# A change to a kernel

A Trainium2 kernel in raw Bass. Each change is traced through the code before it is run; then its result is given, and at the end why.

## The inputs

From the reference program:

~~~python
D_MODEL = 1024
BATCH = 1
SEQ = 512
DEPTH = 1
CTX_LEN = 256
GRID_W = 64
D_MIX = D_MODEL
D_CONV = D_MIX // 2
D_RWKV = D_MIX - D_CONV
RWKV_HEAD = 64
RWKV_HEADS = D_RWKV // RWKV_HEAD
W_LORA = 64
A_LORA = 64
G_LORA = 128
N_DIR = 2
D_FF = ((8 * D_MODEL // 3 + 127) // 128) * 128
PROJ = 3 * D_CONV + 3 * D_RWKV + W_LORA + A_LORA + G_LORA
RMS_EPS = 1e-6
GN_EPS = 64e-5
DECAY_SCALE = math.exp(-0.5)
MIX_WIDTH = D_MODEL
HG_HEADS = 4
HG_DK = 128
HG_DV = 128
HG_KEY_WIDTH = HG_HEADS * HG_DK
HG_VAL_WIDTH = HG_HEADS * HG_DV
HG_CHUNK = 64
ATT_HEADS = 8
ATT_KV_HEADS = 2
ATT_GROUP = ATT_HEADS // ATT_KV_HEADS
ATT_HD = 64
ATT_Q_WIDTH = ATT_HEADS * ATT_HD
ATT_KV_WIDTH = ATT_KV_HEADS * ATT_HD
WINDOW = 128
ATT_BLOCK = 128
HG_COLS = 2 * HG_KEY_WIDTH + 2 * HG_VAL_WIDTH
ATT_COLS = ATT_Q_WIDTH + 2 * ATT_KV_WIDTH
IN_COLS = HG_COLS + ATT_COLS
D_FF_2 = 2816
CONV_W = 3
EPS = 1e-6
_drawn_inputs = setup_inputs
def setup_inputs(seed=0):
    out = dict(first_inputs(seed))
    for name, value in second_inputs(seed + 1).items():
        if name != "x":
            out[name + "_2"] = value
    return out
def setup_inputs(seed=0):
    import zlib
    import numpy as np
    out = dict(_drawn_inputs(seed))
    spreads = {}
    factors = {'ctx': 3.706,
     'c_ctx': 8.0,
     'rw_w_up': 3.573,
     'rw_k_k': 8.0,
     'rw_k_a': 5.677,
     'rw_ln_g': 3.886,
     'rw_ln_b': 8.0,
     'ffn_conv_b': 8.0,
     'b_attn_2': 3.978,
     'hg_norm_w_2': 5.973,
     'sinks_2': 8.0,
     'norm_ffn_w_2': 3.902,
     'conv_b_2': 5.795,
     'final_norm_w_2': 2.865}
    for name, (base, spread) in spreads.items():
        noise = np.random.default_rng([zlib.crc32(name.encode()), seed]).standard_normal(out[name].shape)
        drawn = base * np.exp(spread * noise) if base else spread * noise
        out[name] = __import__('jax').numpy.asarray(drawn.astype(out[name].dtype))
    for name, factor in factors.items():
        out[name] = (out[name] * factor).astype(out[name].dtype)
    return out
~~~

## The kernel

This version passes the check below. Parts that the changes do not touch are left out, as marked.

~~~python
from contextlib import ExitStack
import numpy as np
import concourse.bass as bass
from concourse import mybir
F32 = mybir.dt.float32
F32R = mybir.dt.float32r
U32 = mybir.dt.uint32
ALU = mybir.AluOpType
ACT = mybir.ActivationFunctionType
AX = mybir.AxisListType
P = 128
D = 1024
KB = D // P
TX = 512
TC = 256
# ... lines 16 to 19 left out
GRID_W = 64
GRID_H = TX // GRID_W
# ... lines 22 to 33 left out
NQ = 8
# ... lines 35 to 78 left out
        before, upto = (t < s, t <= s) if d == 0 else (t > s, t >= s)
# ... lines 80 to 97 left out
STAGES = (("ADA1", 8, 1), ("W_IN", 8, 2), ("W_INB", 1, 3), ("W_INC", 4, 4), ("ADA2", 16, 1), ("W_OUT", 4, 2),
# ... lines 99 to 101 left out
for _name, _slots, _per in STAGES:
    SLOT[_name] = _g
    for _ in range(_slots):
# ... lines 105 to 108 left out
PIECE, FREED = {}, []
_n = 0
for _name, _slots, _per in STAGES:
    PIECE[_name] = _n
    for _ in range(_slots):
        if _name not in WHOLE:
            _n += 1 if _name.startswith("DOWN") else 2
            FREED.append(("w_lo", _n))
        else:
            FREED.append(("product", DONE[len(FREED)]))
def in_pairs(eng, n, body, peel=False):
    first = 0
    if peel:
        body(0, 0)
        body(0, 1)
        first = 1
    with eng.Fori(first, n // 2) as i:
        body(i, 0)
        body(i, 1)
    if n % 2:
        body(n // 2, 0)
def two_blocks(nc, xT, ctxT, vec, con, band, w8, w11, lora, gup, outT):
    with ExitStack() as ctx:
# ... lines 132 to 137 left out
        banks = [ctx.enter_context(nc.psum_tensor(f"bank{b}", [P, 512], F32)) for b in range(8)]
# ... lines 139 to 142 left out
        mod = sb("mod", [P, 6 * KB, 2])
        gains = sb("gains", [P, 3, KB])
# ... lines 145 to 147 left out
        rstd_c = sb("rstd_c", [P, TC])
# ... lines 149 to 158 left out
        hf_lo = overlay("hf_lo", at_h, F32R, KB, TX)
        hf_hi = overlay("hf_hi", at_h + KB * TX, F32R, KB, TX)
        at_w = at_h + 2 * KB * TX
        w_up = [overlay(f"w_up{c}", at_w + c * 2 * KB * P, F32R, 2, KB, P) for c in range(2)]
# ... lines 163 to 165 left out
        w_down = [overlay(f"w_down{c}", a, F32R, 2, HALF, P) for c, a in enumerate((at_ffn + n_ffn, at_w))]
        def low_high(name, at, at_high, n, t):
            lo = overlay(f"{name}_lo", at, F32R, n, t)
            return overlay(f"{name}_hi", at_high, F32R, n, t), lo
        def pieces(name, *at):
            return [overlay(f"{name}{c}", a, F32R, 2, KB, P) for c, a in enumerate(at)]
# ... lines 172 to 175 left out
        hc_ = low_high("hc", at_n + KB * TX, at_s + KB * TX, KB, TC)
# ... lines 177 to 185 left out
        w_of = {"W_IN": w_in, "W_INB": w_in, "W_INC": w_in, "W_OUT": w_out, "UP1": w_up, "W_IN2": w_in2,
                "W_OUT2": w_out2, "UP2": w_up}
        arena = sb("arena", [P, NARENA])
        class Area:
            def __init__(self, at=0, of=None):
                self.at, self.of = at, arena if of is None else of
            def take(self, *shape):
# ... lines 193 to 197 left out
                return a.rearrange(f"p ({names}) -> p {names}",
                                   **{f"d{i}": n for i, n in enumerate(shape)}) if len(shape) > 1 else a
        def vcol(name, *shape):
# ... lines 201 to 205 left out
            return a.rearrange(f"p ({names}) -> p {names}", **{f"d{i}": n for i, n in enumerate(shape)})
        def kcol(name, *shape):
            o, w = CON[name]
            a = k_[:, o:o + w]
            if not shape:
                return a
            names = " ".join(f"d{i}" for i in range(len(shape)))
            return a.rearrange(f"p ({names}) -> p {names}", **{f"d{i}": n for i, n in enumerate(shape)})
        def spread(a, *shape):
            return a.unsqueeze(len(a.shape)).broadcast_to([P, *shape])
        ident, ones, headones = kcol("ident"), kcol("ones"), kcol("headones")
        select = kcol("sel", 2, 2)
        quarters = kcol("sums")
        headpair = headones[:, ::HD]
        maskw, masky1 = kcol("maskw", 2, LEVELS - 1, 32), kcol("masky1", 2, 32)
        masknr, maskkr = kcol("masknr", 2, 2 * L), kcol("maskkr", 2, 2 * L)
        reset = kcol("reset")
        level = k_[:, AT_LEVEL:AT_LEVEL + NLEVEL].rearrange("p (l t) -> p l t", l=HLEV)
        hf_b = Area(at_h + KB * TX).take(KB, TX)
        sq_out2 = Area(0).take(KB, TX)
        acc_out = Area(40100).take(TX)
        acc_down = [Area(at_mix + c * TX).take(TX) for c in range(2)]
        A1 = Area()
        kv = A1.take(9, TT)
        px = A1.take(17, TX)
        kk = A1.take(4, TT)
        y_conv, rT, g_lo = px[:, 0:4], px[:, 12:16], px[:, 16]
        y_sum, bonus = px[:, 4:8], px[:, 8:12]
        kT, vT, lowT = kv[:, 0:4], kv[:, 4:8], kv[:, 8]
# ... lines 235 to 241 stand in the diff
        gates = Area(staged).take(2, 2, NC, NJ, L)
        at_scan = staged + 4 * NC * NJ * L
        kk_sq = Area(9 * TT + 4 * TX).take(NJ, TT)
        at_up = at_scan + 4 * KB * P
        up = Area(at_up).take(2, 2, 4, P)
        rkr = Area(at_up + 16 * P).take(4, TX)
        gup_sb = Area(NARENA - 4 * P).take(4 * P)
        xa = Area(0, x[:, :, :].rearrange("p k t -> p (k t)"))
        v_tok = xa.take(NC, NJ, L)
        ada_row2 = xa.take(2, P)
        stat = xa.take(TT // P, 2 * NJ)
        AS, AV = Area(at_scan), Area(4 * TT)
        class Scan:
            def __init__(self):
                self.S = AS.take(2, NJ, HD)
                self.w6 = AS.take(NJ, L)
                self.Y1 = AS.take(NJ, L)
                self.pe = AS.take(NJ, L + 1)
            def rest(self, d):
                A = AS if d else AV
                self.ktrt = A.take(3, NJ, 2 * L)
                self.nr, self.kr = (A.take(2, NJ, 2 * L) for _ in range(2))
                self.cum = A.take(NJ, L)
                self.bh, self.kh, self.X, self.Y, self.gu = (AS.take(NJ, L) for _ in range(5))
                self.w = AS.take(NJ, 32)
                self.tok = AS.take(2, NJ, L)
# ... lines 268 to 270 left out
        for d, sc in enumerate(scans):
# ... lines 272 to 274 left out
        yst, yc, ysq, y_free, y_free2, y_free3, y_rwkv = (A3.take(4, TX) for _ in range(7))
# ... lines 276 to 278 left out
        pad = [A4.take(GRID_H + 2, GRID_W + 2) for _ in range(2)]
        pad1 = [a.rearrange("p y x -> p (y x)")[:, 0:TX + 2] for a in pad]
        conv = [A4.take(TX) for _ in range(2)]
        silu = [A4.take(TX) for _ in range(2)]
        tap_w = [A4.take(10) for _ in range(2)]
# ... lines 284 to 286 left out
        kz = [A5.take(HC + TX) for _ in range(2)]
# ... lines 288 to 294 left out
        v_ch, k_ch, sT, S2, qe, ec, ke, k_tok2, v_tok2 = (A6.take(NH, HC) for _ in range(9))
        de = [A6.take(NH * HC) for _ in range(2)]
        zz = [A6.take(NH * HC) for _ in range(2)]
# ... lines 298 to 305 left out
        hi, nm, dsk, den, esk = (A6.take(NQ) for _ in range(5))
# ... lines 307 to 309 left out
        sem("product", "taken")
        sem("silu_c", "ada_row", "ada_turned", "mod", "squares", "square_sum", "mean_sq", "root", "root_mm", "sq_acc", "normed")
        sem("w_hi", "w_lo", "h_f", "h_hi", "act_hi", "act_lo")
# ... lines 313 to 327 left out
        class Steps:
            def __init__(self, eng, name):
                self.eng, self.sem, self.n, self.per, self.i = eng, s[name], 0, 0, 0
            def do(self, ins):
                ins.then_inc(self.sem, 1)
# ... lines 333 to 357 left out
        st = rstd_c[:, 0:8]
# ... lines 359 to 365 left out
        def _(sp):
            def load(g, i, src, at, used):
                if used is not None:
                    sp.wait_ge(s[used[0]], used[1])
                if src is w8:
# ... lines 371 to 376 left out
            def load_stage(name, src, at, begun=0):
                g = SLOT[name]
                _, n, per = next(st for st in STAGES if st[0] == name)
                for u in range(begun, min(2, n)):
                    load(g + u, 0, src, at + u, FREED[g + u - 2] if g > FIRST else None)
                if n > 3:
                    with sp.Fori(1, n // 2) as i:
                        for u in range(2):
                            by, n0 = FREED[g + u]
                            step = FREED[g + u + 2][1] - n0
                            load(g + u, i, src, at + u, (by, n0 - step + step * i))
# ... lines 388 to 395 left out
            sp.dma_start(ctx_sb, ctxT).then_inc(s["ctx_in"], 16)
# ... lines 397 to 404 left out
            sp.wait_ge(s["product"], DONE[SLOT["W_IN"] - 1])
# ... lines 406 to 414 left out
            sp.wait_ge(s["normed"], 6 * KB)
# ... lines 416 to 420 left out
            for k in range(0, KB, 2):
                sp.wait_ge(s["normed"], 8 * KB + k + 2)
# ... lines 423 to 425 left out
        def _(pe):
            mm = nc.tensor.matmul
            def ada_rows(w, out):
                for k in range(2):
                    for q in range(4):
                        last = mm(out[32 * q:32 * q + 32, :].rearrange("r (c m) -> r c m", c=2), siluc[:, 2 * q + k, :],
                                  w[:, :, 2 * q + k, :], start=k == 0, stop=k == 1, tile_position=(0, 32 * q))
                last.then_inc(s["product"], 1)
            def ada_sums(g):
                pe.wait_ge(s["ada_row"], g + 1)
                for m in range(2 * g, 2 * g + 2):
                    last = mm(banks[3][:, 2 * m:2 * m + 2], ada_row[:, m // 4, P * (m % 4):P * (m % 4) + P], quarters,
# ... lines 438 to 440 left out
            def sum_squares(sq, bank, t):
                for k in range(KB):
                    pe.wait_ge(s["squares"], norms[0] * KB + k + 1)
                    last = mm(bank[:, 0:t], ones, sq[:, k, :], start=k == 0, stop=k == KB - 1)
                last.then_inc(s["square_sum"], 1)
                norms[0] += 1
            def blocks_summed(sums, src, first, last):
                for b, to in enumerate(sums):
                    ins = mm(to, src[:, P * b:P * b + P], ones[:, 0:1], start=first, stop=last)
                return ins
            def sum_rest(acc, count):
                pe.wait_ge(s["sq_acc"], count)
                blocks_summed(sums_a, acc, True, False)
            def sum_last(sq, count):
                pe.wait_ge(s["squares"], count)
                blocks_summed(sums_a, sq, False, True).then_inc(s["square_sum"], 1)
            def root_spread(bank, at):
                for b in range(4):
                    last = mm(bank[:, P * b:P * b + P], st[:, at + b:at + b + 1].broadcast_to([P, P]), ident, start=True,
                              stop=True)
                last.then_inc(s["root_mm"], 1)
            def of_block(a, k):
                return a[k // 4][:, k % 4, :] if isinstance(a, list) else a[:, k, :]
            def split_product(out, w, n, hi, lo, k0, first, last, when=None):
                for k in range(n):
                    if when is not None:
                        pe.wait_ge(s[when[0]], when[1] + k + 1)
                    for m, (a, b) in enumerate(((0, lo), (1, hi), (0, hi))):
# ... lines 469 to 488 stand in the diff
                    body(0, 0)
                    body(0, 1)
                    body(1, 0)
                    before_last()
                    body(1, 1)
                else:
                    in_pairs(pe, n, body, peel=True)
            def head_sums():
                pe.wait_ge(s["head_sq"], NJ)
                pe.wait_ge(s["taken"], 27)
                for j in range(NJ):
                    for b in range(TT // P):
                        last = mm(banks[7][:, 8 * b + 2 * j:8 * b + 2 * j + 2], kk_sq[:, j, P * b:P * b + P], headpair,
                                  start=True, stop=True)
                last.then_inc(s["head_sum"], 1)
# ... lines 504 to 509 stand in the diff
                            pe.wait_ge(s[("gate_in", "val_free")[c]], 2 * i + used + u - 1)
                        first = isinstance(i, int) and i == 0 and u == 0 and c == 0
                        split_product(banks[2 * u + c][:, :], w_up[c], KB, hf_hi, hf_lo, 0, True, True,
                                      ("normed", normed) if first else None)
                        if isinstance(i, int) and i == 0 and u == 0 and beside:
                            beside[c]()
                in_pairs(pe, FB, body, peel=True)
            def ffn_down(name, taken, used):
                n0 = PIECE[name]
                def tile(i, m):
                    start = isinstance(i, int) and m == 0
                    if start:
                        pe.wait_ge(s["gate_in"], used + FB - 1)
                    else:
                        pe.wait_ge(s["taken"], taken + 2 * i + m - 1)
                    for half in range(2):
                        pe.wait_ge(s["w_lo"], 4 * i + n0 + 2 * m + half + 1)
                        split_product(banks[m][:, :], w_down[half], HALF, act_hi, act_lo, HALF * half,
                                      half == 0, half == 1, ("act_lo", used + HALF * half) if start else None)
                tile(0, 0)
                tile(0, 1)
                with pe.Fori(1, KB // 2) as i:
                    tile(i, 0)
                    tile(i, 1)
            pe.wait_ge(s["con_in"], 16)
            sum_squares(hc, banks[0], TC)
# ... lines 536 to 544 left out
            stage("W_IN", [(0, hx, TX), (1, hx, TX)], 0, normed=0)
            pe.wait_ge(s["taken"], 16)
            pe.wait_ge(s["normed"], 2 * KB)
            stage("W_INB", [(0, hx, TX), (1, hx, TX), (1, hc_, TC)], 16)
            pe.wait_ge(s["taken"], 19)
            stage("W_INC", [(0, hx, TX), (0, hc_, TC), (1, hx, TX), (1, hc_, TC)], 19, before_last=head_sums)
# ... lines 551 to 553 left out
            def tiles(out, lhs, rhs):
                for j in range(NJ):
                    for r in HALVES:
                        last = mm(out(j, r), lhs(j, r), rhs(j, r), start=True, stop=True)
                return last
            def kk_spread(j):
                if j:
                    pe.wait_ge(s["pre_out"], j)
                for b in range(TT // P):
                    out = banks[7][:, P * b:P * b + P] if b < 2 else banks[6][:, P * (b - 2):P * (b - 2) + P]
                    for e, r in enumerate(HALVES):
                        last = mm(out[r], stat[:, b, 2 * j + e:2 * j + e + 1].broadcast_to([P, HD]), ident, start=True,
                                  stop=True)
                last.then_inc(s["pre_mm"], 1)
            def gate_terms(i):
# ... lines 569 to 572 left out
                for k, (out, r) in enumerate(((w, HALVES[0]), (a, HALVES[1]))):
                    mm(out[:, :], up[r, d, k, j, :], lowT[r, TC:TT], start=True, stop=True)
                for k in range(2):
                    last = mm(c[:, TC * k:TC * k + TC], up[:, d, k, j, :], lowT[:, 0:TC], start=True, stop=True)
# ... lines 577 to 583 left out
            def bonus_sum(j):
                pe.wait_ge(s["pre_out"], NJ + NC // 2 + j - 1)
                mm(banks[6 + j % 2][:, :], headones, rkr[:, j, :], start=True, stop=True).then_inc(s["pre_mm"], 1)
            pe.wait_ge(s["taken"], TAKEN_IN)
# ... lines 588 to 611 left out
            def scores_b(q, d):
# ... lines 613 to 619 left out
                if q > 0:
                    pe.wait_ge(s[("ada_row", "mod")[d]], (8, 1)[d] + min(q, 8))
# ... lines 622 to 631 left out
            def turned(m, d):
                sc = scans[d]
                done("kr", d, m + 1)
                for k, src in enumerate((sc.bh, sc.kh)):
# ... lines 636 to 638 left out
            def state_in(n, d):
# ... lines 640 to 643 left out
                for j in range(NJ):
                    out = bank[d][3][:, L * j:L * j + L]
                    for r in HALVES:
                        mm(out[r], sc.ktrt[r, n % 3, j, 0:L], sc.S[r, n % 2, j, :], start=True, stop=False)
                    for r in HALVES:
                        last = mm(out[r], sc.kr[r, n % 2, j, 0:L], v_in[r, j, :], start=False, stop=True)
# ... lines 650 to 656 left out
            def state_terms(n, d):
# ... lines 658 to 661 left out
                for j in range(NJ):
                    out = bank[d][3][:, L * j:L * j + L]
                    for r in HALVES:
                        mm(out[r], sc.tok[r, 0, j, :], sc.gu[r, j, :], start=True, stop=False)
                    for r in HALVES:
                        last = mm(out[r], sc.tok[r, 1, j, :], v_in[r, j, :], start=False, stop=True)
                last.then_inc(s[f"ds_mm{d}"], 1)
            def results(n, d):
# ... lines 670 to 672 left out
                pe.wait_ge(s[("ada_row", "mod")[d]], (8, 1)[d] + min(n + 2, 8))
                v_in = v_tok[:, place(d, n) // L]
                for j in range(NJ):
                    out = bank[d][0][:, L * j:L * j + L]
                    for r in HALVES:
                        mm(out[r], sc.S[r, n % 2, j, :], sc.ktrt[r, n % 3, j, L:2 * L], start=True, stop=False)
                    for r in HALVES:
                        mm(out[r], v_in[r, j, :], sc.kr[r, n % 2, j, L:2 * L], start=False, stop=False)
                    for r in HALVES:
                        last = mm(out[r], sc.gu[r, j, :], sc.nr[r, n % 2, j, L:2 * L], start=False, stop=True)
# ... lines 683 to 706 left out
            def ada_parts(n):
                done("nr", 0, n + 2)
                for u in range(2):
# ... lines 710 to 712 left out
                    for k in range(KB // 2):
                        for q in range(4):
                            b = KB * (q // 2) + 4 * (q % 2) + k
                            last = mm(banks[0][32 * q:32 * q + 32, P * u:P * u + P], siluc[:, 4 * (q % 2) + k, :],
                                      w[:, b, :], start=k == 0, stop=k == KB // 2 - 1,
                                      tile_position=(0, 32 * q))
                    last.then_inc(s["product"], 1)
            def ada_select(n):
                pe.wait_ge(s["ada_row"], 8 + n + 2)
                done("nr", 1, n + 2)
                for u in range(2):
                    for c in range(2):
                        last = mm(banks[4][:, 4 * u + 2 * c:4 * u + 2 * c + 2], ada_row2[:, u, :], select[:, c, :],
# ... lines 726 to 788 left out
            for j in range(NJ):
                mm(banks[j][:, :], headones, y_sum[:, j, :], start=True, stop=True).then_inc(s["y_mean"], 1)
            for j in range(NJ):
                mm(banks[4 + j][:, :], gup_sb[:, j * P:(j + 1) * P], g_lo, start=True,
                   stop=True).then_inc(s["gate_mm"], 1)
            for j in range(NJ):
                pe.wait_ge(s["head_sq"], NJ + j + 1)
                for b in range(4):
                    last = mm(banks[0][:, 8 * b + 2 * j:8 * b + 2 * j + 2], ysq[:, j, P * b:P * b + P], headpair,
# ... lines 798 to 800 left out
            for j in range(NJ):
                for b in range(4):
                    for e, r in enumerate(HALVES):
                        last = mm(banks[j][r, P * b:P * b + P], yst[:, b, j, e:e + 1].broadcast_to([P, HD]), ident,
                                  start=True, stop=True)
                last.then_inc(s["y_root_mm"], 1)
            pe.wait_ge(s["normed"], 3 * KB)
# ... lines 808 to 816 left out
            pe.wait_ge(s["taken"], 43 + KB - 1)
# ... lines 818 to 822 left out
            mm(sums_b[3], acc_down[1][:, last_block], ones[:, 0:1], start=True, stop=False)
            mm(sums_b[3], hf_b[:, KB - 1, last_block], ones[:, 0:1], start=False,
# ... lines 825 to 828 left out
            stage("W_IN2", [(0, h2, TX), (1, h2, TX)], 51, normed=4 * KB)
            pe.wait_ge(s["taken"], 51 + 22)
            def mixer2(i):
                first = isinstance(i, int) and i == 0
# ... lines 833 to 837 left out
                for j in range(4):
                    for g in range(2):
                        last = mm(banks[4 + j][:, 256 * g:256 * g + 256], q_ch[:, j, :],
# ... lines 841 to 848 left out
                for l in range(1, HLEV + 2):
# ... lines 850 to 854 left out
                    for hd in range(NH):
                        zl = zz[l % 2].rearrange("p (h t) -> p h t", h=NH)
                        if l <= HLEV:
                            last = mm(heads(b)[:, hd, :], zl[:, hd, :], zl[:, hd, :], start=True, stop=True)
                        else:
                            last = mm(heads(b)[:, hd, :], k_ch[:, hd, :], q2d(i, hd), start=True, stop=True)
# ... lines 861 to 870 left out
                for hd in range(NH):
                    mm(heads(banks[3])[:, hd, :], v_tok2[:, hd, :], sT[:, hd, :], start=True, stop=False)
                    last = mm(heads(banks[3])[:, hd, :], S2[:, hd, :], qe[:, hd, :], start=False, stop=True)
# ... lines 874 to 882 left out
                for hd in range(NH):
                    last = mm(heads(banks[3])[:, hd, :], k_tok2[:, hd, :], v_tok2[:, hd, :], start=True, stop=True)
# ... lines 885 to 891 left out
                for j in range(4):
                    for n, (g, c) in enumerate(((0, 0), (0, 1), (1, 0), (1, 1))):
                        last = mm(heads(banks[5])[:, j, :], vz[:, g, c, :], pT[:, 4 * j + 2 * g + c, :],
# ... lines 895 to 901 left out
            with pe.Fori(1, NB) as i:
                mixer2(i)
            pe.wait_ge(s["h_S"], NB)
            for hd in range(NH):
                pe.wait_ge(s["head_sq"], 2 * NJ + hd + 1)
                mm(banks[hd][:, :], ones, sq2[:, hd, :], start=True, stop=True).then_inc(s["head_sum"], 1)
            pe.wait_ge(s["normed"], 7 * KB)
# ... lines 909 to 922 left out
        def _(se):
# ... lines 924 to 938 left out
            def high(w, g, blocks, at, used, i, step):
                slot_ready(se, g, i)
                se.wait_ge(s["product"], used + step * i)
                act_f(w[:, 0], slot_view(g)[:, at:at + blocks, :], ACT.Copy).then_inc(s["w_hi"], 1)
            def split_up(name, i, u, c):
                p0 = DONE[SLOT[name] - 1]
                used = p0 if isinstance(i, int) and i == 0 and u == 0 else p0 + 2 * u - 2 + c + 1
                high(w_of[name][c], SLOT[name] + u, KB, c * KB, used, i, 4)
            def split_down(name, i, m, half):
                p0 = DONE[SLOT[name] - 1]
                start = isinstance(i, int) and i == 0 and m == 0
                g = SLOT[name] + 2 * m + half
                slot_ready(se, g, 2 * i)
                if not (start and half == 0):
                    se.wait_ge(s["product"], p0 if start else p0 + 2 * m + half - 1 + 4 * i)
# ... lines 954 to 958 left out
            def squares_split(name, taken, to, gain=None, then=None):
                for j in range(4):
                    for c in range(2):
# ... lines 962 to 964 left out
                        elif then:
                            high(w_up[c], SLOT[then], KB, c * KB, DONE[SLOT[name] - 1], 0, 0)
                        se.wait_ge(s["taken"], taken + m + 1)
                        if gain is not None:
                            act_f(hf_hi[:, m, :], x[:, m, :], ACT.Copy, scale=gain[:, m:m + 1]).then_inc(s["h_hi"], 1)
                        act_f(to[:, m, :], x[:, m, :], ACT.Square).then_inc(s["squares"], 1)
            split_n = [0]
            def split_input(to, src, ready, count):
                for k, (a, b) in enumerate(zip(to, src)):
                    se.wait_ge(s[ready], count + k + 1)
                    act_f(a, b, ACT.Copy).then_inc(s["h_hi"], 1)
            def split_normed(shift, to=hf_hi, src=hf):
                for k in range(KB):
                    se.wait_ge(s["h_f"], split_n[0] + k + 1)
                    bias = 0.0 if shift is None else shift[:, k:k + 1]
                    act_f(to[:, k, :], src[:, k, :], ACT.Copy if shift is None else ACT.Identity,
                          bias=bias).then_inc(s["h_hi"], 1)
                split_n[0] += KB
            se.wait_ge(s["ctx_in"], 16)
            squares(ctx_sb, hc)
            se.wait_ge(s["x_in"], 16)
            squares(x, h)
            root(rstd_c[:, :])
            root(rstd[:, :])
            for g in range(8):
                if g == 7:
                    for c in range(2):
                        high(w_in[c], FIRST, KB, c * KB, 5, 0, 0)
                se.wait_ge(s["product"], g + 1)
                at = 2 * P * (g % 2)
# ... lines 995 to 1001 stand in the diff
            p_in = DONE[SLOT["W_IN"] - 1]
            def next_high(name, i, u, c, used, step):
                g = SLOT[name] + u + 1
                high(w_of[name][c], g, KB, c * KB, used, i, step)
            def take_x(i, u):
                for c in range(2):
                    m = 4 * i + 2 * u + c
# ... lines 1009 to 1015 stand in the diff
            take(kv[:, 0, TC:TT], banks[1][:, :], p_in + 18)
            take(kv[:, 0, 0:TC], banks[2][:, 0:TC], p_in + 19)
            def take_xc(i, u):
                for c in range(4):
                    m = 1 + 4 * i + 2 * u + c // 2
                    to = kv[:, bass.ds(m, 1), TC:TT] if c % 2 == 0 else kv[:, bass.ds(m, 1), 0:TC]
                    if c % 2 == 0 and not (isinstance(i, int) and i == 1 and u == 1):
                        next_high("W_INC", i, u, c // 2, p_in + 19 + 4 * u + c + 2, 8)
                    take(to, banks[4 * u + c][:, 0:TX if c % 2 == 0 else TC], p_in + 20 + 8 * i + 4 * u + c)
            def key_squares(j):
                act_f(kk_sq[:, j, :], kT[:, j, :], ACT.Square, scale=vcol("kk")[:, j:j + 1]).then_inc(s["head_sq"], 1)
            take_xc(0, 0)
            se.wait_ge(s["taken"], 23)
            se.wait_ge(s["conv_ready"], 1)
            for j in range(3):
                key_squares(j)
            take_xc(0, 1)
            se.wait_ge(s["taken"], 25)
            key_squares(3)
            take_xc(1, 0)
            se.wait_ge(s["head_rec"], 1)
            act_f(stat, stat, ACT.Sqrt).then_inc(s["head_root"], 1)
            take_xc(1, 1)
            se.wait_ge(s["taken"], TAKEN_IN)
            act_f(lowT[0:64, :], lowT[0:64, :], ACT.Tanh).then_inc(s["low_tanh"], 1)
            for i in range(2 * NJ):
# ... lines 1042 to 1044 left out
                for k, b in enumerate((w, a)):
# ... lines 1046 to 1059 left out
            def decay_exps(q):
                for d, sc in enumerate(scans):
# ... lines 1062 to 1068 left out
                for d, sc in enumerate(scans):
# ... lines 1070 to 1084 left out
            for n in range(-2, NC):
# ... lines 1086 to 1092 left out
                if -1 <= n < 7:
                    se.wait_ge(s["product"], DONE[SLOT["ADA2"] + 2 * (n + 1) + 1])
# ... lines 1095 to 1119 left out
            split_normed(mod[:, 3 * KB:4 * KB, 0])
            def ffn(first, up, down, taken, name):
# ... lines 1122 to 1125 left out
                def first_tap(i, u):
                    se.wait_ge(s["first_tap"], 4 * i + 2 * u + 1)
                    se.wait_ge(s["gate_in"], 2 * i + u + 1)
                    if not (isinstance(i, int) and i == 0):
# ... lines 1130 to 1132 left out
                def body(i, u, last=False):
                    start = isinstance(i, int) and i == 0
                    if not (start and first == 0):
                        se.wait_ge(s["conv"], first + 2 * i + u - 1)
                    if name == 1:
                        f0 = VEC["fcw"][0] + 10 * (2 * i + u)
                        act_f(tap_w[u], v[:, bass.ds(f0, 10)], ACT.Copy).then_inc(s["first_tap"], 1)
                        se.wait_ge(s["product"], p0 + 4 * i + 2 * u + 1)
# ... lines 1141 to 1163 left out
                with se.Fori(1, FB // 2 - 1) as i:
# ... lines 1165 to 1168 left out
                def tile(i, m, last=False):
# ... lines 1170 to 1172 left out
                    se.wait_ge(s["taken"], taken + 2 * i + m + 1)
# ... lines 1174 to 1179 left out
                with se.Fori(0, KB // 2 - 1) as i:
# ... lines 1181 to 1187 left out
            split_normed(None, h2[0], h)
# ... lines 1189 to 1191 left out
            def take2(i, u):
                for c in range(2):
                    m = 4 * i + 2 * u + c
                    next_high("W_IN2", i, u, c, p_in2 + 2 * u + c + 1, 4)
                    take(pr[:, m, :] if isinstance(i, int) else pr[:, bass.ds(m, 1), :], banks[2 * u + c][:, :],
                         p_in2 + 4 * i + 2 * u + c + 1)
            in_pairs(se, 8, take2)
            bias = vcol("batt")
            for j in range(4):
                next_high("W_IN2", 4, j // 2, j % 2, p_in2 + j + 1, 4)
                act_f(aq[:, j, :], banks[j][:, :], ACT.Identity, bias=bias[:, j:j + 1]).then_inc(s["taken"], 1)
            se.wait_ge(s["pads2"], 4)
            se.wait_ge(s["product"], p_in2 + 21)
            act_f(kz[0][0:64, HC:], banks[0][0:64, :], ACT.Identity, bias=bias[0:64, 4:5]).then_inc(s["act_step"], 1)
            act_f(kz[1][64:128, HC:], banks[0][64:128, :], ACT.Identity,
                  bias=bias[64:128, 4:5]).then_inc(s["taken"], 1)
            se.wait_ge(s["product"], p_in2 + 22)
            act_f(vp[:, HC:], banks[1][:, :], ACT.Identity, bias=bias[:, 5:6]).then_inc(s["taken"], 1)
# ... lines 1210 to 1216 left out
            def mixer2(i):
                first = isinstance(i, int) and i == 0
# ... lines 1219 to 1257 left out
            with se.Fori(1, NB) as i:
# ... lines 1259 to 1274 left out
        def _(pool):
# ... lines 1276 to 1278 left out
            pool.wait_ge(s["product"], DONE[SLOT["ADA2"] - 1])
            for d, sc in enumerate(scans):
# ... lines 1281 to 1294 left out
            for n in range(-2, NC - 2):
                q = n + 2
                for d, sc in enumerate(scans):
# ... lines 1298 to 1301 left out
                for d, sc in enumerate(scans):
# ... lines 1303 to 1306 left out
                for d, sc in enumerate(scans):
                    done("einv", d, q + 1)
                    times(sc.bh, sc.bh, sc.cum, "bh", d)
                if q >= NCC:
                    for d, sc in enumerate(scans):
# ... lines 1312 to 1314 left out
                for d, sc in enumerate(scans):
# ... lines 1316 to 1320 left out
            def accumulate(pairs, base):
                n = len(pairs)
                for k in range(1, KB - 1):
                    pool.wait_ge(s["squares"], base + n * (k + 1))
                    for e, (acc, sq) in enumerate(pairs):
                        if k > 1:
                            steps.last(n - 1 if k < KB - 2 else n - 1 - e)
                        ins = nc.gpsimd.tensor_tensor(acc, sq[:, 0, :] if k == 1 else acc, sq[:, k, :], ALU.add)
                        if k < KB - 2:
                            steps.do(ins)
                        else:
                            ins.then_inc(s["sq_acc"], 1)
            accumulate([(acc_out, hf)], 2 * KB)
            def act_low(first):
                with nc.gpsimd.Fori(0, FB // 2) as i:
# ... lines 1336 to 1342 left out
            pool.wait_ge(s["taken"], 51)
# ... lines 1344 to 1350 left out
            def mixer2(i):
                first = isinstance(i, int) and i == 0
# ... lines 1353 to 1366 left out
            pool.wait_ge(s["taken"], 73)
# ... lines 1368 to 1370 left out
            with pool.Fori(1, NB) as i:
                mixer2(i)
            accumulate([(acc_out, sq_out2)], 5 * KB)
            pool.wait_ge(s["taken"], 81)
# ... lines 1375 to 1379 left out
        def _(dve):
# ... lines 1381 to 1389 left out
            def token_means(to, sums, inc=None):
                norms[0] += 1
                dve.wait_ge(s["square_sum"], norms[0])
                for b, a in enumerate(sums):
# ... lines 1394 to 1398 left out
            def token_roots_twice():
# ... lines 1400 to 1404 left out
                for b, a in enumerate(sums_b):
# ... lines 1406 to 1412 left out
            def norm(to, src, r, gain):
                for k in range(KB):
                    V.scalar_tensor_tensor(to[:, k, :], src[:, k, :], gain[:, k:k + 1], r, ALU.mult,
                                           ALU.mult).then_inc(s["normed"], 1)
            split_n = [0]
            split_n = [0]
            def low_input(low, whole, high):
                split_n[0] += 1
                dve.wait_ge(s["h_hi"], split_n[0])
                V.tensor_tensor(low, whole, high, ALU.subtract).then_inc(s["normed"], 1)
            def norm_split(gain, shift=None, to=hf, src=x, r=rstd[:, :], parts=(hf_hi, hf_lo)):
                for k in range(KB + 1):
                    if k < KB:
                        V.scalar_tensor_tensor(to[:, k, :], src[:, k, :], gain[:, k:k + 1], r, ALU.mult,
                                               ALU.mult).then_inc(s["h_f"], 1)
                    if k > 0:
                        high, low, whole = parts[0][:, k - 1, :], parts[1][:, k - 1, :], to[:, k - 1, :]
                        if shift is None:
                            low_input(low, whole, high)
                        else:
                            split_n[0] += 1
                            dve.wait_ge(s["h_hi"], split_n[0])
                            V.scalar_tensor_tensor(low, whole, shift[:, k - 1:k], high, ALU.add,
                                                   ALU.subtract).then_inc(s["normed"], 1)
            def rooted():
                norms_done[0] += 1
                dve.wait_ge(s["root"], norms_done[0])
            def root_spread(n):
                dve.wait_ge(s["root_mm"], n)
            def low_up(name, i, u, c):
                dve.wait_ge(s["w_hi"], 4 * i + PIECE[name] + 2 * u + c + 1)
                w = w_of[name][c]
                V.tensor_tensor(w[:, 1], slot_view(SLOT[name] + u)[:, c * KB:c * KB + KB, :], w[:, 0],
                                ALU.subtract).then_inc(s["w_lo"], 1)
            def low_down(name, i, m, half):
                dve.wait_ge(s["w_hi"], 4 * i + PIECE[name] + 2 * m + half + 1)
                w = w_down[half]
                V.tensor_tensor(w[:, 1], slot_view(SLOT[name] + half, HALF), w[:, 0],
                                ALU.subtract).then_inc(s["w_lo"], 1)
            norms_done = [0]
            dve.wait_ge(s["vec_in"], 16)
            mean_square(rstd_c[:, :], banks[0], TC)
            mean_square(rstd[:, :], banks[1], TX)
            for c in range(2):
                low_up("W_IN", 0, 0, c)
            dve.wait_ge(s["ada_turned"], 1)
            V.tensor_tensor(mod[:, 0:16, :], banks[3][:, 0:32].rearrange("p (m c) -> p m c", c=2),
                            spread(vcol("adab")[:, 0:16], 16, 2), ALU.add).then_inc(s["mod"], 1)
            dve.wait_ge(s["mod"], 1)
            for c in range(2):
                steps.do(V.scalar_tensor_tensor(gains[:, c, :], mod[:, 8:16, c], 1.0, vcol("n1"), ALU.add,
                                                ALU.mult))
            steps.last()
# ... lines 1466 to 1472 stand in the diff
                        low_up(name, i, u, c)
                slot(0, 1)
                with dve.Fori(1, n // 2) as i:
                    slot(i, 0)
                    slot(i, 1)
                slot(n // 2, 0)
            def low_slot(i, u):
# ... lines 1480 to 1485 stand in the diff
            cw = vcol("conva", 3, 4)
            cb, u_, t_ = px[:, 0:4], px[:, 4:8], px[:, 8:12]
            low_slot(4, 0)
            dve.wait_ge(s["taken"], 12)
            steps.do(V.tensor_tensor(u_, u_, t_, ALU.mult))
            steps.last()
            for j in range(4):
                steps.do(V.tensor_scalar(t_[:, j, :], u_[:, j, :], cw[:, 1, j:j + 1], None, ALU.mult))
            low_slot(4, 1)
            steps.last()
            for j in range(4):
                steps.do(V.scalar_tensor_tensor(t_[:, j, 1:TX], u_[:, j, 0:TX - 1], cw[:, 0, j:j + 1],
                                                t_[:, j, 1:TX], ALU.mult, ALU.add))
            steps.last()
            for j in range(4):
                steps.do(V.scalar_tensor_tensor(t_[:, j, 0:TX - 1], u_[:, j, 1:TX], cw[:, 2, j:j + 1],
                                                t_[:, j, 0:TX - 1], ALU.mult, ALU.add))
            steps.last()
            V.tensor_tensor(cb, cb, t_, ALU.mult).then_inc(s["conv_ready"], 1)
            low_slot(5, 0)
            low_slot(5, 1)
            dve.wait_ge(s["taken"], 25)
            for j in range(NJ):
                V.scalar_tensor_tensor(rkr[:, j, :], rT[:, j, :], vcol("rk")[:, j:j + 1], kT[:, j, TC:TT], ALU.mult,
                                       ALU.mult).then_inc(s["rkr"], 1)
            low_up("W_IN", 6, 0, 0)
            low_up("W_IN", 6, 0, 1)
# ... lines 1513 to 1546 left out
            def keys(q):
                for d, sc in enumerate(scans):
# ... lines 1549 to 1552 left out
                for d, sc in enumerate(scans):
# ... lines 1554 to 1599 left out
            def state_out(n):
                for d, sc in enumerate(scans):
# ... lines 1602 to 1616 left out
            for n in range(-2, NC):
# ... lines 1618 to 1636 left out
                if ada:
                    at = 16 + 4 * (n + 1)
                    dve.wait_ge(s["ada_turned"], n + 3)
                    V.tensor_tensor(mod[:, at:at + 4, :], banks[4][:, 0:8].rearrange("p (m c) -> p m c", c=2),
                                    spread(vcol("adab")[:, at:at + 4], 4, 2), ALU.add).then_inc(s["mod"], 1)
# ... lines 1642 to 1704 left out
            def residual_tile(p0, p, m, bank, gate):
                dve.wait_ge(s["product"], p0 + p)
                xm = x[:, m, :] if isinstance(m, int) else x[:, bass.ds(m, 1), :].rearrange("p a t -> p (a t)")
                if gate is None:
                    V.tensor_tensor(xm, bank[:, :], xm, ALU.add).then_inc(s["taken"], 1)
                else:
                    V.scalar_tensor_tensor(xm, bank[:, :], mod[:, bass.ds(gate + m, 1), 0], xm, ALU.mult,
                                           ALU.add).then_inc(s["taken"], 1)
            def residual(name, gate=None, low=None, then=None):
                p0 = DONE[SLOT[name] - 1]
                def low_part(m):
                    split_n[0] += 1
                    dve.wait_ge(s["h_hi"], split_n[0])
                    V.scalar_tensor_tensor(hf_lo[:, m, :], x[:, m, :], low[:, m:m + 1], hf_hi[:, m, :], ALU.mult,
                                           ALU.subtract).then_inc(s["normed"], 1)
                for j in range(4):
                    for c in range(2):
# ... lines 1722 to 1727 left out
                        if low is not None and m > 0:
                            low_part(m - 1)
                if low is not None:
# ... lines 1731 to 1733 left out
            steps.do(V.scalar_tensor_tensor(gain2[:, :], mod[:, 4 * KB:5 * KB, 0], 1.0, vcol("n2"), ALU.add,
# ... lines 1735 to 1740 left out
            norm_split(gain2, mod[:, 3 * KB:4 * KB, 0], r=banks[4][:, :])
            def ffn(first, up, down, taps, per, gate=None, scale=None):
                p0 = DONE[SLOT[up] - 1]
                def body(i, u, last=False):
                    if not last:
                        low_up(up, i + u, 1 - u, 0)
                    if scale is not None:
                        dve.wait_ge(s["product"], p0 + 4 * i + 2 * u + 1)
# ... lines 1749 to 1760 left out
                    if scale is not None:
                        steps.do(V.tensor_tensor(silu[u], silu[u], scale, ALU.mult))
                        steps.last()
                    dve.wait_ge(s["product"], p0 + 4 * i + 2 * u + 2)
# ... lines 1765 to 1768 left out
                with dve.Fori(1, FB // 2 - 1) as i:
# ... lines 1770 to 1783 left out
                with dve.Fori(0, KB // 2 - 1) as i:
# ... lines 1785 to 1788 left out
            def taps_grid(i, u):
                to = conv[u].rearrange("p (y x) -> p y x", y=GRID_H)
                for n in range(1, 9):
                    if n > 1:
                        steps.last()
                    ins = V.scalar_tensor_tensor(to, pad[u][:, n // 3:n // 3 + GRID_H, n % 3:n % 3 + GRID_W],
                                                 tap_w[u][:, n:n + 1], to, ALU.mult, ALU.add)
                    if n < 8:
                        steps.do(ins)
                ins.then_inc(s["conv"], 1)
            def taps_causal(i, u):
# ... lines 1800 to 1802 left out
                for n in range(1, 3):
                    steps.last()
                    ins = V.scalar_tensor_tensor(conv[u], pad1[u][:, n:n + TX], v[:, bass.ds(f0 + n, 1)], conv[u],
                                                 ALU.mult, ALU.add)
                    if n < 2:
                        steps.do(ins)
                ins.then_inc(s["conv"], 1)
# ... lines 1810 to 1815 left out
            norm_split(gain2, to=h, r=banks[4][:, :], parts=h2)
# ... lines 1817 to 1824 left out
            dve.wait_ge(s["taken"], 73)
# ... lines 1826 to 1843 left out
            def mixer2(i):
                first = isinstance(i, int) and i == 0
# ... lines 1846 to 1856 left out
                steps.do(V.tensor_reduce(hi, pp, AX.X, ALU.max))
                steps.last()
                steps.do(V.tensor_tensor(hi, hi, sink_order, ALU.max))
                steps.last()
                V.tensor_scalar(nm, hi, -1.0, None, ALU.mult).then_inc(s["a_nm"], 1)
                V.tensor_tensor(dsk, sink_order, hi, ALU.subtract).then_inc(s["a_ds"], 1)
# ... lines 1863 to 1932 left out
            with dve.Fori(1, NB) as i:
# ... lines 1934 to 2040 left out
~~~

## The check

Each version is built for the chip and then run in the instruction-level simulator with its race detector on. The run must end, and the outputs must be finite and agree with the reference within bounds. A version can fail by a data race, a semaphore race, a deadlock, NaN or inf, wrong values, a read of memory that it has not written, or a refusal by the build. The simulator fills memory that was never written with NaN and refuses most reads of bytes that still belong to an earlier tile.

## Change 1, to the kernel above

~~~diff
--- before.py
+++ after.py
@@ -235,7 +235,7 @@
         staged = A1.at
         h = A1.take(KB, TX)
         hc = A1.take(KB, TC)
-        ctx_sb = px[:, 0:4].rearrange("p a (b t) -> p (a b) t", b=2)
+        ctx_sb = px[:, 12:16].rearrange("p a (b t) -> p (a b) t", b=2)
         ada_w = [Area(staged + 6144 + 2 * KB * P * g) for g in range(7)] + [Area(0)]
         ada_w = [a.take(2, KB, P) for a in ada_w]
         ada_row = Area(2 * KB * P).take(4, 4 * P)
@@ -469,20 +469,35 @@
                         ins = mm(out, w[:, a, k, :], of_block(b, k0 + k),
                                  start=first and k == 0 and m == 0, stop=last and k == n - 1 and m == 2)
                 ins.then_inc(s["product"], 1)
+            def paired_product(outs, ws, hi, lo, normed):
+                for k in range(KB):
+                    pe.wait_ge(s["normed"], normed + k + 1)
+                    for out, w in zip(outs, ws):
+                        for m, (a, b) in enumerate(((0, lo), (1, hi), (0, hi))):
+                            ins = mm(out, w[:, a, k, :], of_block(b, k), start=k == 0 and m == 0,
+                                     stop=k == KB - 1 and m == 2)
+                        if k == KB - 1:
+                            ins.then_inc(s["product"], 1)
             def stage(name, prods, taken, normed=None, before_last=None):
                 n0 = PIECE[name]
                 n = next(st[1] for st in STAGES if st[0] == name)
                 q = len(prods)
                 def body(i, u):
                     start = isinstance(i, int) and i == 0
+                    if start and u == 0 and normed is not None:
+                        pe.wait_ge(s["w_lo"], n0 + 2)
+                        if taken > 1:
+                            pe.wait_ge(s["taken"], taken)
+                        paired_product([banks[c][:, 0:t] for c, (_, _, t) in enumerate(prods)], w_of[name],
+                                       *prods[0][1], normed)
+                        return
                     for c, (blk, (hi, lo), t) in enumerate(prods):
                         pe.wait_ge(s["w_lo"], 4 * i + n0 + 2 * u + blk + 1)
                         if not start:
                             pe.wait_ge(s["taken"], 2 * q * i + taken + q * u + c + 1 - 2 * q)
                         if before_last and (i, u, c) == (1, 1, 3):
                             pe.wait_ge(s["head_rec"], 1)
-                        split_product(banks[q * u + c][:, 0:t], w_of[name][blk], KB, hi, lo, 0, True, True,
-                                      ("normed", normed) if start and u == 0 and c == 0 and normed is not None else None)
+                        split_product(banks[q * u + c][:, 0:t], w_of[name][blk], KB, hi, lo, 0, True, True)
                 if n == 1:
                     body(0, 0)
                 elif before_last:
@@ -504,6 +519,10 @@
             def ffn_up(name, used, normed, beside=()):
                 n0 = PIECE[name]
                 def body(i, u):
+                    if isinstance(i, int) and i == 0 and u == 0 and not beside:
+                        pe.wait_ge(s["w_lo"], n0 + 2)
+                        paired_product([banks[c][:, :] for c in range(2)], w_up, hf_hi, hf_lo, normed)
+                        return
                     for c in range(2):
                         pe.wait_ge(s["w_lo"], 4 * i + n0 + 2 * u + c + 1)
                         if not (isinstance(i, int) and i == 0):
@@ -995,7 +1014,6 @@
                 act_f(ada_row[:, g // 2, at:at + 2 * P], banks[4 + g % 4][:, 0:2 * P],
                       ACT.Copy).then_inc(s["ada_row"], 1)
             split_normed(mod[:, 0:8, 0], hx[0], h)
-            split_normed(mod[:, 0:8, 1], hc_[0], hc)
             def take(to, bank, product, **kw):
                 se.wait_ge(s["product"], product)
                 act_f(to, bank, ACT.Copy, **kw).then_inc(s["taken"], 1)
@@ -1009,7 +1027,12 @@
                     next_high("W_IN", i, u, c, p_in + 2 * u + c + 1, 4)
                     take(px[:, m, :] if isinstance(i, int) else px[:, bass.ds(m, 1), :], banks[2 * u + c][:, :],
                          p_in + 4 * i + 2 * u + c + 1)
-            in_pairs(se, 8, take_x)
+            take_x(0, 0)
+            split_normed(mod[:, 0:8, 1], hc_[0], hc)
+            take_x(0, 1)
+            with se.Fori(1, 4) as i:
+                take_x(i, 0)
+                take_x(i, 1)
             next_high("W_INB", 0, 0, 0, p_in + 17, 0)
             take(px[:, 16, :], banks[0][:, :], p_in + 17)
             next_high("W_INB", 0, 0, 1, p_in + 19, 0)
@@ -1466,7 +1489,6 @@
             rooted()
             rooted()
             norm_split(gains[:, 0], mod[:, 0:8, 0], h, x, rstd[:, :], hx)
-            norm_split(gains[:, 1], mod[:, 0:8, 1], hc, ctx_sb, rstd_c[:, :], hc_)
             def low_pieces(name, n):
                 def slot(i, u):
                     for c in range(2):
@@ -1480,6 +1502,7 @@
                 for c in range(2):
                     low_up("W_IN", i, u, c)
             low_slot(0, 1)
+            norm_split(gains[:, 1], mod[:, 0:8, 1], hc, ctx_sb, rstd_c[:, :], hc_)
             with dve.Fori(1, 4) as i:
                 low_slot(i, 0)
                 low_slot(i, 1)
~~~

### Trace

1. The hunks in order.
   - `ctx_sb` moves from `px[:, 0:4]` to `px[:, 12:16]`.
   - PE gains `paired_product`. It runs k outside and the two outputs inside, and with its callers' waits touches banks 0 and 1, `w_lo`, `normed`, `product` and sometimes `taken`. `stage` uses it for slot 0 when `normed` is given.
   - `ffn_up` uses it for slot 0 when `beside` is empty.
   - ScalarE: `split_normed(..., hc_[0], hc)` moves between `take_x(0, 0)` and `take_x(0, 1)`. `in_pairs` is opened into those two calls and `Fori(1, 4)`.
   - VectorE: the context `norm_split` moves after `low_slot(0, 1)`.

2. Placement of `ctx_sb`. `kv` is 9*768 = 6912 elements, so `px` is 6912..15616 and `px[:, 12:16]` is 13056..15104. The slice [4, 512] still splits to [8, 256].
   Early tenants of the arena: `ada_w[7]` is 0..2048 and `ada_row` is 2048..4096. `staged` is 15616+3072 = 18688; `h` and `hc` start there, and the other `ada_w` start at `staged + 6144`. None meets 13056..15104.
   Could `w_in`, `hx` or `hc_` lie there? Their overlay lines are partly left out. `take_x` at i = 3 writes `px` 12..15 while `hx` is still needed by W_INB, `hc_` by W_INC and `w_in` by later slots, so an overlap would already break the passing version.

3. Is `ctx_sb` overwritten before its last read? Its reader is now the late context norm on VectorE. Each of its eight products increments `h_f`, to 16. ScalarE's second `split_normed` has `split_n` = 8 and waits `h_f` 9..16 before it goes on. Writes before it: `take_x(0, 0)` fills `px` 0 and 1. That would hit the old place, and the move to 12..15 answers it. Tiles 12..15 are written at i = 3, after `h_f` 16. Closed.
   The DMA into `ctx_sb` is read by ScalarE after `ctx_in`. VectorE reads it after the squares, sums and roots that follow from that wait.

4. Cycle test over the first slot.
   - VectorE: W_IN (0,0,0) and (0,0,1) lows come early, then the x norm, giving `h_f` 1..8 and `normed` 1..8 against `h_hi` 1..8 from ScalarE's first `split_normed`.
   - PE: waits `w_lo` n0+2 (already produced), then `normed` 1..8. Products reach p_in+1 and p_in+2.
   - ScalarE `take_x(0, 0)`: the c=0 high waits p_in+1, the take waits the same, and c=1 waits p_in+2. This gives `w_hi` 3 and 4 of the stage.
   - VectorE `low_slot(0, 1)` waits exactly those and gives `w_lo` 3 and 4.
   - VectorE context norm and ScalarE `split_normed`: `h_f` 9..16, `h_hi` 9..16, `normed` 9..16. Both engines stand at this block at the same time, and neither needs a product.
   - PE `body(0, 1)`: `start` is true, so no `taken` wait; with `w_lo` n0+4 it fills banks 2 and 3. ScalarE `take_x(0, 1)` then waits p_in+3 and p_in+4.
   No cycle appears. PE's wait `normed` >= 2*KB before W_INB is met long before then. Most SP lines around the loads are left out; the printed `product` wait is unaffected.

5. Middle and last trips. `Fori(1, 4)` on ScalarE gives m = 4..15, with the same formulas as before. VectorE's loop is unchanged. `take_x` with integer i takes the `px[:, m, :]` form, [128, 512] against a [128, 512] bank. 8 slots times 2 makes 16 takes, as `pe.wait_ge(s["taken"], 16)` needs.

6. Weight reuse with the interleaved order. ScalarE overwrites `w_in[0][:, 0]` after p_in+1. In `paired_product` that increment sits on the last matmul that reads `w_in[0]`, k = 7, m = 2. `w_in[1]` is read three matmuls more and guarded by p_in+2. The `ins` incremented is that output's own last one, since the `if` lies inside the loop over outputs. Closed.

7. PSUM. Two accumulation groups are open at once, in banks 0 and 1. The Trainium skill's PSUM page makes the `first_mm` clear local to one bank, so neither clears the other. `start` is only at k = 0, m = 0 and `stop` at k = 7, m = 2, per output. ScalarE reads bank 0 while PE finishes bank 1: different banks, no collision.
   Was bank 1 free that early? In W_IN it held the x mean square, which VectorE read before the root; `normed` 1 comes after that. Bank 3 was read for `mod` before the x norm, hence before `body(0, 1)`.

8. W_IN2 passes `taken` = 51, `normed` = 4*KB. PE now waits `taken` >= 51 first. Earlier it waits 43+7 = 50, and the eighth residual tile gives 51. That tile feeds the square sum, so it precedes `normed` 33, and the wait cannot block. Both prods use `h2`, so `prods[0][1]` serves both, and blk is 0 then 1, matching the zip with `w_in2`. The norm's `r` is `banks[4]`, apart from banks 0 and 1.
   Does `w_lo` n0+2 come before any product of this stage? `low_pieces` begins at `slot(0, 1)`, so both pieces of slot 0 are outside it. ScalarE's highs for that slot are left out.

9. `ffn_up` without `beside`. VectorE's first body line is `low_up(up, i + u, 1 - u, 0)`, slot 1 piece 0, which waits `w_hi` of PIECE+3. `w_lo` grows one at a time in order, so pieces 0 and 1 precede it. On ScalarE, `split_up` and the `then` highs use p0 for slot 0, both c. So w_lo n0+2 needs no product of this stage. Banks 0 and 1 were emptied by residual tiles that precede the norm. The `product` count remains 2 per slot.

10. Longer lives. `rstd_c` must survive until the late norm, and the space of `hc` must stay free for it. `st = rstd_c[:, 0:8]` is first written by a later token mean, on VectorE behind its `square_sum` wait. `hc` at `staged + 4096` neighbours buffers (`gates`, scan) filled only after the input stage. `split_n` is unaffected by `low_slot`, which uses `w_hi`. On VectorE the low of block k-1 waits `h_hi`, which followed `h_f` of that block, so the same-engine read is ordered by a semaphore.

11. Weighing. No count disagrees, and no wait depends on a later increment of its own engine. The riskiest new access is the late read of `ctx_sb` beside the `px` takes. It is closed by the new address together with `se.wait_ge(s["h_f"], split_n[0] + k + 1)` ahead of `take_x(0, 1)`. The remaining doubt is in the left-out SP and overlay lines. The forecast is a pass.

Verdict before the run: it passes the check (chance of passing: 87 in 100).

### Result

The version passed the check. It also gave the right result on a Trainium2 chip.

## Why change 1 passed

A near version deadlocked:

~~~text
DeadlockException: Deadlock detected!
simulate(): machine quiescent with 60 timeline(s) still parked — deadlock:
  core 0 I-10436: parked on SemWait { wait: SyncWait { sync_type: semaphore, id: 104, ant_name: Some("con_in2"), wait_mode: sem_ge_imm, wait_value: Some(16), wait_reg: None }, receive_overhead_ns: 8 }
  core 0 I-10955: parked on SemWait { wait: SyncWait { sync_type: semaphore, id: 124, ant_name: Some("w_hi"), wait_mode: sem_ge_imm, wait_value: Some(3), wait_reg: None }, receive_overhead_ns: 7 }
[cut]
~~~

From that version to this one:

~~~diff
--- before.py
+++ after.py
@@ -236,5 +236,5 @@
         h = A1.take(KB, TX)
         hc = A1.take(KB, TC)
-        ctx_sb = px[:, 0:4].rearrange("p a (b t) -> p (a b) t", b=2)
+        ctx_sb = px[:, 12:16].rearrange("p a (b t) -> p (a b) t", b=2)
         ada_w = [Area(staged + 6144 + 2 * KB * P * g) for g in range(7)] + [Area(0)]
         ada_w = [a.take(2, KB, P) for a in ada_w]
@@ -1015,5 +1015,4 @@
                       ACT.Copy).then_inc(s["ada_row"], 1)
             split_normed(mod[:, 0:8, 0], hx[0], h)
-            split_normed(mod[:, 0:8, 1], hc_[0], hc)
             def take(to, bank, product, **kw):
                 se.wait_ge(s["product"], product)
@@ -1029,5 +1028,10 @@
                     take(px[:, m, :] if isinstance(i, int) else px[:, bass.ds(m, 1), :], banks[2 * u + c][:, :],
                          p_in + 4 * i + 2 * u + c + 1)
-            in_pairs(se, 8, take_x)
+            take_x(0, 0)
+            split_normed(mod[:, 0:8, 1], hc_[0], hc)
+            take_x(0, 1)
+            with se.Fori(1, 4) as i:
+                take_x(i, 0)
+                take_x(i, 1)
             next_high("W_INB", 0, 0, 0, p_in + 17, 0)
             take(px[:, 16, :], banks[0][:, :], p_in + 17)
~~~

The break would come from how ScalarE and VectorE interleave around the second slot of W_IN. VectorE runs `low_slot(0, 1)` before the context norm. Its first `low_up` waits for `w_hi` 0 + 2 + 0 + 1 = 3, which ScalarE supplies through `next_high` in `take_x(0, 0)`. Here that call precedes `split_normed(mod[:, 0:8, 1], hc_[0], hc)`, so VectorE gets `w_hi` 3 and 4, reaches the context norm and supplies `h_f` 9..16.

The near version kept the context `split_normed` before all of `take_x`. ScalarE waited for `h_f` 9, which only the VectorE norm behind `low_slot(0, 1)` could give, while VectorE waited for `w_hi` 3. The message prints exactly that `w_hi` wait, value 3. It is cut before any `h_f` wait, so that half comes from the code. The `con_in2` wait is likely a consequence. The rule, from the code: each engine issues in program order, and the two engines may not stand at waits that each need a signal behind the other's wait.

The new order makes `take_x(0, 0)` write `px` 0 and 1 before `ctx_sb` is last read. `px[:, 12:16]` keeps the context clear until i = 3, after `h_f` 16. The old address with the new order is not run.

The trace in hindsight. The forecast was right. Step 4 decided it: it walks both engines through `take_x(0, 0)`, `low_slot(0, 1)` and the context norm, and finds `w_hi` 3 and 4 given before `h_f` 9..16. Step 3 closes the overwrite of `ctx_sb`. Two details are wrong. Step 9 says that the `then` highs use `p0` for slot 0. They wait for `DONE[SLOT[name] - 1]`, the product count before the stage called `name`, not for the `p0` that `split_up` takes from the up stage. Neither count needs a product of the up stage. Step 10 says that `hc` neighbours `gates`. `gates` starts at `staged` and runs past `hc`, so the two share addresses, and only the later filling of `gates` keeps `hc` safe. Step 2 rested on left-out overlay lines and on the passing version for `w_in`, `hx` and `hc_`. Steps 8 and 9 rested partly on left-out lines: the highs for slot 0 of W_IN2, the caller behind the `then` highs, and the banks of the residual tiles. The pass shows no fault there in the simulator, and the chip run gave the right result.

To carry over. When a block that two engines share through semaphores is moved on one of them, walk both queues together to see that the two never stand at waits that each need a signal behind the other's wait. Then check that the block's source buffer survives the writes that now precede it.
